# A change to a kernel

A Trainium2 kernel in Tile. Each change is traced through the code before it is run; then its result is given, and at the end why.

## The inputs

From the reference program:

~~~python
D_MODEL = 1024
BATCH = 1
SEQ = 256
DEPTH = 2
CHUNK = 64
N_MEM = 256
HEAD_DIM = 64
MIX_WIDTH = (D_MODEL * 3) // 4
N_MIX_HEADS = MIX_WIDTH // HEAD_DIM
MEM_WIDTH = D_MODEL - MIX_WIDTH
N_MEM_HEADS = MEM_WIDTH // HEAD_DIM
D_FF = 2816
DECAY_LORA = 64
AAA_LORA = 64
GATE_LORA = 128
Q_BLOCK = 128
N_MIXERS = 2
N_RWKV = (DEPTH + 1) // 2
N_SB = DEPTH // 2
ALPHA = (2 * DEPTH) ** 0.25
BETA = (8 * DEPTH) ** -0.25
LN_EPS = 1e-5
LNX_EPS = 64e-5
RWKV_SHIFT = 3 * MIX_WIDTH + DECAY_LORA + AAA_LORA + GATE_LORA
RWKV_IN = RWKV_SHIFT + MEM_WIDTH
SB_IN = 3 * MIX_WIDTH + MEM_WIDTH
kernel_name = "hybrid_rwkv7_stickbreak_macaron_deepnorm"
_drawn_inputs = setup_inputs
def setup_inputs(seed: int = 0) -> dict:
    key = jax.random.key(seed)
    ks = jax.random.split(key, 32)
    f32 = jnp.float32
    d, f, c = D_MODEL, D_FF, MIX_WIDTH
    def nrm(k, shape, scale):
        return jax.random.normal(k, shape, f32) * scale
    return {
        "x": nrm(ks[0], (BATCH, SEQ, d), 1.0),
        "mem": nrm(ks[1], (BATCH, N_MEM, d), 1.0),
        "ffn1_w_gate": nrm(ks[2], (DEPTH, d, f), d ** -0.5),
        "ffn1_w_up": nrm(ks[3], (DEPTH, d, f), d ** -0.5),
        "ffn1_w_down": nrm(ks[4], (DEPTH, f, d), BETA * f ** -0.5),
        "ffn2_w_gate": nrm(ks[5], (DEPTH, d, f), d ** -0.5),
        "ffn2_w_up": nrm(ks[6], (DEPTH, d, f), d ** -0.5),
        "ffn2_w_down": nrm(ks[7], (DEPTH, f, d), BETA * f ** -0.5),
        "ln_g": 1.0 + nrm(ks[8], (DEPTH, 3, d), 0.02),
        "ln_b": nrm(ks[9], (DEPTH, 3, d), 0.02),
        "w_out": nrm(ks[10], (DEPTH, d, d), BETA * d ** -0.5),
        "w_mem_kv": nrm(ks[11], (d, 2 * MEM_WIDTH), d ** -0.5),
        "rwkv_w_in": nrm(ks[12], (N_RWKV, d, RWKV_IN), d ** -0.5),
        "rwkv_mu": jax.random.uniform(ks[13], (N_RWKV, RWKV_SHIFT), f32),
        "rwkv_w0": jax.random.uniform(ks[14], (N_RWKV, c), f32, -6.0, -1.0),
        "rwkv_w_up": nrm(ks[15], (N_RWKV, DECAY_LORA, c), 0.1 * DECAY_LORA ** -0.5),
        "rwkv_a0": nrm(ks[16], (N_RWKV, c), 0.5),
        "rwkv_a_up": nrm(ks[17], (N_RWKV, AAA_LORA, c), 0.5 * AAA_LORA ** -0.5),
        "rwkv_g_up": nrm(ks[18], (N_RWKV, GATE_LORA, c), GATE_LORA ** -0.5),
        "rwkv_k_k": 1.0 + nrm(ks[19], (N_RWKV, c), 0.1),
        "rwkv_k_a": 1.0 + nrm(ks[20], (N_RWKV, c), 0.1),
        "rwkv_r_k": nrm(ks[21], (N_RWKV, N_MIX_HEADS, HEAD_DIM), 0.1),
        "rwkv_lnx_g": 1.0 + nrm(ks[22], (N_RWKV, c), 0.02),
        "rwkv_lnx_b": nrm(ks[23], (N_RWKV, c), 0.02),
        "sb_w_in": nrm(ks[24], (N_SB, d, SB_IN), d ** -0.5),
    }
def setup_inputs(seed=0):
    import zlib
    import numpy as np
    out = dict(_drawn_inputs(seed))
    spreads = {}
    factors = {'rwkv_w_up': 8.0,
     'rwkv_k_k': 5.52,
     'rwkv_k_a': 3.299,
     'rwkv_lnx_g': 27.489,
     'rwkv_lnx_b': 74.033,
     'mem': 2.807,
     'rwkv_r_k': 4.077}
    for name, (base, spread) in spreads.items():
        noise = np.random.default_rng([zlib.crc32(name.encode()), seed]).standard_normal(out[name].shape)
        drawn = base * np.exp(spread * noise) if base else spread * noise
        out[name] = __import__('jax').numpy.asarray(drawn.astype(out[name].dtype))
    for name, factor in factors.items():
        out[name] = (out[name] * factor).astype(out[name].dtype)
    return out
~~~

## The kernel

This version passes the check below. Parts that the changes do not touch are left out, as marked.

~~~python
import heapq
import math
import random
from contextlib import contextmanager
from itertools import chain
import numpy as np
import concourse.bass as bass
import concourse.tile as tile
from concourse import mybir
from concourse._compat import with_exitstack
F32 = mybir.dt.float32
F32R = mybir.dt.float32r
I32 = mybir.dt.int32
AF = mybir.ActivationFunctionType
ALU = mybir.AluOpType
AX = mybir.AxisListType
PSUM = bass.MemoryType.PSUM
P = 128
D = 1024
KT = D // P
SEQ = 256
NHALF = SEQ // P
DEPTH = 2
C = 64
HD = 64
MIX = 768
NT = MIX // P
NH = MIX // HD
MEMW = 256
NMH = MEMW // HD
DFF = 2816
FC = 256
NFC = DFF // FC
ALPHA = (2 * DEPTH) ** 0.25
LN_EPS = 1e-5
LNX_EPS = 64e-5
SHIFT = 2560
NEG = -1e30
NRAW = 10
NHI = 9
NLO = 9
HEAD = 1
LAGS = ((5, 8), (4, 8))
FIRST = 2
PRE = (0, 3)
RW = dict(p0=0, p1=0, p2=0, p3=0, p4=0, lb=0, sub=14, rb=0.5, kq=1, nat=0.5, dy=4, dt=2, c0=1.0, c1=1, c2=1.5, c3=2, t0=0, t1=10)
SB = dict(z0=3.0, z1=0, ln=2.0, e0=1.0, e1=1.5, o=6.0)
HOLD = (2, 4)
TAIL = (2, 2)
AHEAD = dict(PE=0.0, DVE=200.0, ACT=0.0)
WAIT = 10.7565
SWITCH = 192.08
SHY = 1000.0
BOOST = 18.0075
BESIDE = (True, False)
WHOLE = (((0, 1, 2, 3, 4, 5, 6, 8, 9, 10), (0, 1, 2, 4, 5, 6, 7, 8, 9)), ((), ()))
LINE = 16
MEMTAG = "gu"
PARTED = (1,)
ORDERS = ((0, 1, 2, 3), (3, 0, 1, 2), (3, 0, 1, 2), (3, 0, 1, 2))
BLK = 16
_LEVELS = [16, 32]
def _constants():
    i = np.arange(P)
    c, s = i // C, i % C
    t = np.arange(C)
    cols = {}
    cols["ident"] = np.eye(P)
    tri = np.zeros((P, 2, C + 1))
    for cc in range(2):
        tri[:, cc, :] = (c[:, None] == cc) & (s[:, None] <= np.arange(C + 1)[None, :] - 1)
    cols["tric"] = (-math.exp(-0.5) * tri).reshape(P, -1)
    mqr = np.stack([t[None, :] > s[:, None], t[None, :] >= s[:, None]], 1)
    cols["mqr"] = mqr.reshape(P, -1)
    lv = []
    for b in _LEVELS:
        lv.append((s[:, None] // (2 * b) == t[None, :] // (2 * b)) & (s[:, None] // b % 2 == 1) & (t[None, :] // b % 2 == 0))
    cols["lvl"] = np.stack(lv, 1).reshape(P, -1)
    cols["quad"] = s[:, None] // 32 == np.arange(2)[None, :]
    cols["lane"] = i[:, None] % 32 // BLK == np.arange(2)[None, :]
    cols["tri"] = (i[:, None] >= i[None, :])
    cols["ones"] = np.ones((P, P))
    cols["neg"] = np.where(i[:, None] < i[None, :], 0.0, NEG)
    rk = np.zeros((P, NT, NH))
    for j in range(NT):
        for p in range(2):
            rk[p * HD:(p + 1) * HD, j, 2 * j + p] = 1.0
    cols["hsel"] = rk.reshape(P, -1)
    where, off, arrs = {}, 0, []
    for n, a in cols.items():
        a = np.asarray(a, dtype=np.float32).reshape(P, -1)
        where[n] = (off, off + a.shape[1])
        off += a.shape[1]
        arrs.append(a)
    return np.ascontiguousarray(np.concatenate(arrs, 1)), where
_CONST, _WHERE = _constants()
class Op:
    __slots__ = ("i", "eng", "calls", "took", "lag", "after", "opens", "closes", "pri", "func", "port", "left", "ready",
                 "end", "users", "kb", "turns", "mode", "share", "spent", "fine", "parts", "round", "places", "ways")
class Engine_:
    def __init__(self, plan, name, real):
        self.plan, self.name, self.real = plan, name, real
    def __getattr__(self, method):
        return lambda *a, **k: self.plan.add(self.name, getattr(self.real, method), method, a, k)
SETS = (("Exp", "Tanh"), ("Sigmoid", "Tanh"), ("Ln",), ("Silu", "Tanh"))
LINK = 45.0
AGAIN = 32.0
LAND = 3200.0
WINDOW = 3413.0
ROUNDS = 24
SHAKES = (0.0, 100.0, 300.0)
PATIENCE = 8
SEED = 144
TURN = 47040.0
class Plan:
    def __init__(self, nc):
        self.real = nc
        self.ops, self.seen, self.slots, self.tag_of = [], {}, {}, {}
        self.bias, self.groups, self.lead, self.pools, self.size, self.buffer = 0.0, {}, {}, {}, {}, {}
        self.tensor, self.vector, self.scalar, self.gpsimd, self.sync = (
            Engine_(self, n, getattr(nc, r)) for n, r in
            (("PE", "tensor"), ("DVE", "vector"), ("ACT", "scalar"), ("POOL", "gpsimd"), ("SP", "sync")))
        self.index, self.bundle = {}, None
    @contextmanager
    def together(self):
        self.bundle = []
        yield
        o, self.bundle = self.bundle[0], None
        self.close(o)
    def close(self, o):
        o.turns = [j for j, real in o.after.items() if not real]
        o.after = list(o.after)
        if o.eng != "PE":
            return
        free, t, work = {}, 0.0, 0.0
        for took, places, share in o.parts:
            t = max([t] + [free.get(x, 0.0) for x in places])
            free.update((x, t + took) for x in places)
            work += took * share
        o.took = max(free.values())
        o.share = min(1.0, work / o.took)
    def slot(self, pool, shape, dtype, tag, name, bufs):
        handle = bass.PSumTensorHandle if pool.name == "ps" else bass.SBTensorHandle
        tile = handle(name, list(shape), dtype)[:]
        key = pool.name, tag
        self.tag_of[name] = key
        self.pools[key] = pool
        self.slots[key] = max(bufs, self.slots.get(key, 0))
        self.size[key] = max(-(-int(np.prod(shape[1:])) // LINE) * LINE, self.size.get(key, 0))
        return tile
    def region(self, ap):
        step = ap.ap[0][0]
        p0, f0 = divmod(ap.offset, step) if step else (0, ap.offset)
        dims = tuple((s, n) for s, n in ap.ap[1:] if n > 1 and s)
        key = (f0, dims)
        if key not in self.index:
            idx = np.array([f0])
            for s, n in dims:
                idx = (idx[:, None] + s * np.arange(n)[None, :]).ravel()
            self.index[key] = idx
        return p0 // 32, (p0 + ap.ap[0][1] - 1) // 32 + 1, self.index[key]
    def add(self, eng, fn, method, a, k, either=False):
        if self.bundle and eng == "PE":
            o = self.bundle[0]
# ... lines 165 to 181 left out
    def copy(self, dst, src, scale=None):
        k = {} if scale is None else dict(scale=scale)
        o = self.add("ACT", self.real.scalar.activation, "activation", (dst, src, AF.Copy), k, True)
        act = o.calls, o.took, o.lag, o.port
        if scale is None:
            call = self.real.vector.tensor_copy, (dst, src), {}
        else:
            call = self.real.vector.tensor_scalar, (dst, src, scale, None, ALU.mult), {}
        o.eng = "DVE"
        ptr = [(scale, False)] if isinstance(scale, bass.AP) else []
        self.price(o, "tensor_scalar", [(dst, True), (src, False)] + ptr, *call[1:])
        o.ways = dict(ACT=act, DVE=([call], o.took, o.lag, o.port))
        self.take(o, "ACT")
        return o
    @staticmethod
    def take(o, eng):
        o.eng = eng
        o.calls, o.took, o.lag, o.port = o.ways[eng]
    def touch(self, o, x, w):
# ... lines 201 to 209 left out
        if not st["ops"] and name in self.tag_of:
            key = self.tag_of[name]
            self.in_turn((key, key[0] in ("tmp", "ps") and self.bias < 0.0), o)
        elif st["ops"] and name in self.tag_of and st["ops"][0] != o.i:
            dep.setdefault(st["ops"][0], False)
        if not st["ops"] or st["ops"][-1] != o.i:
            st["ops"].append(o.i)
# ... lines 217 to 251 left out
        else:
            st["reads"].append((o.i, q0, q1, idx))
    def in_turn(self, key, o):
        g = self.groups.setdefault(key, [])
        if not g or g[-1] != o.i:
            g.append(o.i)
    def price(self, o, method, aps, a, k):
        free = lambda x: int(np.prod([n for _, n in x.ap[1:]])) if len(x.ap) > 1 else 1
        sb = lambda x: x.space != PSUM
        o.func, o.port, o.kb = None, False, 0.0
        outs = [x for x, w in aps if w]
        ins = [x for x, w in aps if not w]
# ... lines 264 to 311 left out
    def order(self, given=()):
# ... lines 313 to 342 left out
        def offer(o):
            for e in o.ways or (o.eng,):
                avail[e].append(o)
# ... lines 346 to 349 left out
        def earliest(o):
            t = o.ready
            for key, n in o.places:
                f = free[key]
                if len(f) < n:
                    return None
                t = max(t, f[0][0] if n == 1 else sorted(f)[n - 1][0])
            return t
        while done < len(ops):
# ... lines 359 to 382 left out
            def rank(x):
                t, o = x
                p = o.pri + (t - t_e) * WAIT
                if e == "ACT" and o.func and o.func not in SETS[table]:
                    p += SWITCH
                if e == "PE" and o.mode != mode and mode != (False, False):
                    p += TURN
                return p
# ... lines 391 to 526 left out
    def issue(self, tc):
        order = self.improve()
        real, kind = {}, {}
        def at(x):
            if not isinstance(x, bass.AP) or x.tensor.name not in self.tag_of:
                return x
            key = self.tag_of[x.tensor.name]
            t = real[key, self.buffer[x.tensor.name]]
            width, own = self.size[key], int(np.prod(x.tensor.shape[1:]))
            p0, f0 = divmod(x.offset, own)
            y = bass.AP(t.tensor, p0 * width + f0, [[width, x.ap[0][1]]] + [list(d) for d in x.ap[1:]])
            return y if x.dtype == t.dtype else y.bitcast(x.dtype)
        with tc.manual_schedule():
            for _, _, o in order:
                for x in (x for _, a, k in o.calls for x in chain(a, k.values())):
                    if isinstance(x, bass.AP) and x.tensor.name in o.opens:
                        key = self.tag_of[x.tensor.name]
                        place = key, self.buffer[x.tensor.name]
                        if kind.get(place) != x.tensor.dtype:
                            kind[place] = x.tensor.dtype
                            real[place] = self.pools[key].tile([P, self.size[key]], x.tensor.dtype, bufs=1,
# ... lines 548 to 551 left out
def kernel_body(ctx, tc, const, x, mem, f1g, f1u, f1d, f2g, f2u, f2d, ln_g, ln_b, w_out, w_mem_kv,
                      rw_in, r_mu, r_w0, r_wup, r_a0, r_aup, r_gup, r_kk, r_ka, r_rk, r_lng, r_lnb, sb_in, out):
    nc = Plan(tc.nc)
    pool = lambda name, **k: ctx.enter_context(tc.tile_pool(name=name, bufs=1, **k))
    cp, wp, xp, mp, tp_, psp = (pool("const"), pool("w"), pool("x"), pool("mix"), pool("tmp"), pool("ps", space=PSUM))
    uid = [0]
    def nm(s):
        uid[0] += 1
        return f"{s}_{uid[0]}"
    def new(pool, shape, dtype, tag, name, bufs=1):
        return nc.slot(pool, shape, dtype, tag, nm(name), bufs)
    def ps(tag):
        return new(psp, [P, 512], F32, tag, "ps", 2)
    cst = cp.tile([P, _CONST.shape[1]], F32, tag="cst", name="cst")
    nc.in_turn("load", nc.sync.dma_start(cst[:, :P], const[:, :P]))
    K_ = lambda n: cst[:, _WHERE[n][0]:_WHERE[n][1]]
    ident = K_("ident")
# ... lines 569 to 571 left out
    def bc(ap, axis, shape):
        return ap.unsqueeze(axis).to_broadcast(shape)
    def half_sl(hf):
        return slice(hf * P, (hf + 1) * P)
    def piece(shape, *srcs):
        n = int(np.prod(shape))
# ... lines 578 to 581 left out
        m = shape[-1] // len(srcs)
        made = [nc.sync.dma_start(v(raw)[..., i * m:(i + 1) * m], src) for i, src in enumerate(srcs)]
        for o in made:
            nc.in_turn("load", o)
        first = nc.scalar.activation(hi, raw, AF.Copy)
        nc.in_turn("hi", first)
        made.append(nc.vector.tensor_sub(lo, raw, hi.bitcast(F32)))
        nc.in_turn("lo", made[-1])
        nc.lead.update((o.i, first.i) for o in made + [first])
        return v(hi), v(lo)
    def cols_pieces(w, c0, n, order=None):
        wv = w.rearrange("(k p) c -> p k c", p=P)
        m = D // n
        res = []
        for i in order or range(KT // m):
            h, l = piece((m, n), wv[:, i * m:(i + 1) * m, c0:c0 + n])
            res += [(i * m + j, h[:, j], l[:, j]) for j in range(m)]
        return res
    def mm3(o, sh, sl, wh, wl, start, stop):
        with nc.together():
            nc.tensor.matmul(o, sh, wh, start=start, stop=False)
            nc.tensor.matmul(o, sh, wl, start=False, stop=False)
            nc.tensor.matmul(o, sl, wh, start=False, stop=stop)
    def cols_mm(o, xT, pieces):
        for i, (k, h, l) in enumerate(pieces):
            mm3(o, xT[0][:, k], xT[1][:, k], h, l, i == 0, i == KT - 1)
            yield
    def split_T(src_ps, dst, j0, n):
        hi, lo = dst
        sp = src_ps[:, :n * P].rearrange("p (k t) -> p k t", t=P)
        nc.scalar.activation(hi[:, j0:j0 + n], sp, AF.Copy)
        nc.vector.tensor_sub(lo[:, j0:j0 + n], sp, hi[:, j0:j0 + n].bitcast(F32))
    def to_T(src, dst, j0, n):
        for g in range(0, n, 4):
            m = min(4, n - g)
            pt = ps("tp")
            with nc.together():
                for i in range(m):
                    nc.tensor.transpose(pt[:, i * P:(i + 1) * P], src[:, (g + i) * P:(g + i + 1) * P], ident)
            split_T(pt, dst, j0 + g, m)
    xTt = [xp.tile([P, KT, SEQ], F32R, tag=n, name=n) for n in ("xTh", "xTl")]
    def half_T(hf):
        return tuple(t[:, :, half_sl(hf)] for t in xTt)
    def load_gb(g, b):
        res = []
        for v in (g, b):
            res.append(new(wp, [P, D], F32, "raw", "gb", NRAW))
            nc.in_turn("load", nc.sync.dma_start(res[-1], v.partition_broadcast(P)))
        return res
    def rsqrt(dst, a, n):
        t = new(tp_, [P, NH], F32, "nw", "nw", 2)[:, :n]
        nc.vector.tensor_scalar(dst.bitcast(I32), a.bitcast(I32), -0.5, float(0x5F3759DF - 2 ** 22 - 2 ** 30), ALU.mult, ALU.add)
        for _ in range(3):
            if n == 1:
                nc.vector.scalar_tensor_tensor(t, dst, dst, a, ALU.mult, ALU.mult)
            else:
                nc.vector.tensor_tensor(t, dst, dst, ALU.mult)
                nc.vector.tensor_tensor(t, t, a, ALU.mult)
            nc.vector.scalar_tensor_tensor(dst, t, 1.5, dst, ALU.add, ALU.mult)
    def layer_norm(xt, banks, scale, eps, gb):
# ... lines 642 to 644 left out
        for n in range(2):
            sl = slice(n * 512, (n + 1) * 512)
            nc.vector.scalar_tensor_tensor(xt[:, sl], xt[:, sl], scale, banks[n], ALU.mult, ALU.add)
            nc.vector.bn_stats(st[:, n], xt[:, sl])
# ... lines 649 to 651 left out
        for n in range(2):
            sl = slice(n * 512, (n + 1) * 512)
            nc.vector.scalar_tensor_tensor(xt[:, sl], xt[:, sl], mv[:, 0:1], g[:, sl], ALU.subtract, ALU.mult)
            nc.vector.scalar_tensor_tensor(xt[:, sl], xt[:, sl], mv[:, 2:3], b[:, sl], ALU.mult, ALU.add)
    xs = [None] * NHALF
    xT = [half_T(hf) for hf in range(NHALF)]
    acc = [None] * NHALF
    todo = [0] * NHALF
    def open_acc(hf):
        acc[hf] = [ps(f"acc{hf}"), ps(f"acc{hf}")]
    def turn_x(hf):
        to_T(xs[hf], xT[hf], 0, KT)
    def chain_work(f):
        def g(*a, **k):
            nc.bias -= BOOST
            r = f(*a, **k)
            nc.bias += BOOST
            return r
        return g
    def chain_steps(gen):
        while True:
            nc.bias -= BOOST
            try:
                n = next(gen)
            except StopIteration:
                nc.bias += BOOST
                return
            nc.bias += BOOST
            yield n
    @chain_work
    def norm(hf, scale, eps, gb, last=False):
        layer_norm(xs[hf], acc[hf], scale, eps, gb)
        if last:
            for n in range(2):
                nc.sync.dma_start(out[0, half_sl(hf), n * 512:(n + 1) * 512], xs[hf][:, n * 512:(n + 1) * 512])
        else:
            turn_x(hf)
    def ffn_block(w, c, halves, beside, whole):
        gv, uv, dv = (m.rearrange("(k p) c -> p k c", p=P) for m in w)
        fs = slice(c * FC, (c + 1) * FC)
        gu = [piece((2, 2 * FC), *(v[:, 2 * g:2 * g + 2, fs] for v in (gv, uv))) for g in range(4)]
        if whole:
            dn = [new(wp, [P, D], F32, "raw", "raw", NRAW) for _ in range(2)]
            for q, t in enumerate(dn):
                nc.in_turn("load", nc.sync.dma_start(t, dv[:, 2 * c + q, :]))
        else:
            dn = [piece((D,), dv[:, 2 * c + q, :]) for q in range(2)]
        state = {}
        for hf in halves:
            if todo[hf] == 0:
                open_acc(hf)
                todo[hf] = NFC
            state[hf] = todo[hf] == NFC, todo[hf] == 1
            todo[hf] -= 1
        def down(hf, *h):
            first, last = state[hf]
            for f, n in ((0, 0), (1, 0), (0, 1), (1, 1)) if last else ((0, 0), (0, 1), (1, 0), (1, 1)):
                sl = slice(n * 512, (n + 1) * 512)
                start, stop = first and f == 0, last and f == 1
                if whole:
                    yield nc.tensor.matmul(acc[hf][n], h[0][:, f], dn[f][:, sl], start=start, stop=stop)
                else:
                    yield mm3(acc[hf][n], h[0][:, f], h[1][:, f], dn[f][0][:, sl], dn[f][1][:, sl], start, stop)
        def gated(dst, g, u):
            if beside:
                nc.scalar.activation(dst, g, AF.Tanh, scale=0.5)
                nc.vector.scalar_tensor_tensor(dst, dst, 1.0, g, ALU.add, ALU.mult)
                nc.vector.scalar_tensor_tensor(dst, dst, 0.5, u, ALU.mult, ALU.mult)
            else:
                nc.scalar.activation(dst, g, AF.Silu)
                nc.vector.tensor_tensor(dst, dst, u, ALU.mult)
# ... lines 723 to 729 left out
        for hf in halves:
            hs[hf] = new(tp_, [P, FC], F32, "ta", "h", 2)
            gated(hs[hf], o[hf][:, :FC], o[hf][:, FC:])
        def turn_h():
            res = []
            for hf in halves:
                if whole:
                    hT = new(tp_, [P, 2, P], F32, "tb", "hT", 2)
                    nc.copy(hT, turned(hs[hf], 0, 2))
                    res.append(down(hf, hT))
                else:
                    hT = new(tp_, [P, 2, 2, P], F32R, "tb", "hT", 2)
                    to_T(hs[hf], (hT[:, 0], hT[:, 1]), 0, 2)
                    res.append(down(hf, hT[:, 0], hT[:, 1]))
            return res
        return turn_h
    memKT = cp.tile([P, 2, SEQ], F32, tag="memKT", name="memKT")
    memV = cp.tile([P, 2, MEMW], F32, tag="memV", name="memV")
    def memory_kv():
        rows = [new(wp, [P, D], F32, "raw", "mem", NRAW) for _ in range(NHALF)]
        for hf, mt in enumerate(rows):
            nc.in_turn("load", nc.sync.dma_start(mt, mem[0, half_sl(hf), :]))
        o = [ps("gu") for _ in range(NHALF)]
        for g in range(2):
            mT = [new(wp, [P, D], F32R, t, "mT", n).rearrange("p (s k t) -> p s k t", s=NHALF, t=P) for t, n in (("hi", NHI), ("lo", NLO))]
            for hf, mt in enumerate(rows):
                to_T(mt[:, g * 512:(g + 1) * 512], [t[:, hf] for t in mT], 0, 4)
            for k, h, l in cols_pieces(w_mem_kv, 0, 512, (2 * g, 2 * g + 1)):
                for hf in range(NHALF):
                    mm3(o[hf], mT[0][:, hf, k % 4], mT[1][:, hf, k % 4], h, l, k == 0, k == KT - 1)
                yield
        for hf in range(NHALF):
            mk = new(tp_, [P, MEMW], F32, "ta", "mk", 2)
            nc.copy(mk, o[hf][:, :MEMW])
            nc.copy(memV[:, hf], o[hf][:, MEMW:])
            pt = ps("tp")
            with nc.together():
                for j in range(2):
                    nc.tensor.transpose(pt[:, j * P:(j + 1) * P], mk[:, j * P:(j + 1) * P], ident)
            nc.copy(memKT[:, :, half_sl(hf)], pt[:, :2 * P].rearrange("p (j t) -> p j t", t=P))
    def mem_attention(hf, mqT, tag=None):
        tag = tag or f"acc{hf}"
        rs = new(tp_, [P, 3, NMH], F32, "rs", "rs", 2)
        banks = [ps(tag).rearrange("p (j m) -> p j m", j=2) for p in range(2)]
        rows = [slice(p * HD, (p + 1) * HD) for p in range(2)]
        with nc.together():
            for j in range(2):
                for p, pr in enumerate(rows):
                    nc.tensor.matmul(banks[p][:, j], mqT[pr, j], memKT[pr, j], start=True, stop=True)
        turned_e = []
        for p, scv in enumerate(banks):
            two = slice(2 * p, 2 * p + 2)
            nc.vector.tensor_reduce(rs[:, 0, two], scv, AX.X, ALU.max, negate=True)
            e = new(tp_, [P, 2, SEQ], F32, "ta", "e", 2)
            for j in range(2):
                nc.scalar.activation(e[:, j], scv[:, j], AF.Exp, bias=rs[:, 0, 2 * p + j:2 * p + j + 1],
                                     accum_out=rs[:, 1, 2 * p + j:2 * p + j + 1])
            nc.vector.reciprocal(rs[:, 2, two], rs[:, 1, two])
            for j in range(2):
                nc.copy(e[:, j], e[:, j], rs[:, 2, 2 * p + j:2 * p + j + 1])
            pt = ps("tp")
            with nc.together():
                for j in range(2):
                    for m in range(2):
                        i = 2 * j + m
                        nc.tensor.transpose(pt[:, i * P:(i + 1) * P], e[:, j, m * P:(m + 1) * P], ident)
            turned_e.append(new(tp_, [P, 2, 2, P], F32, "tb", "eT", 2))
            nc.copy(turned_e[-1], pt.rearrange("p (j m t) -> p j m t", j=2, m=2))
        o = ps(tag)
        ov = o[:, :MEMW].rearrange("p (j t) -> p j t", j=2)
        with nc.together():
            for j in range(2):
                for m in range(2):
                    for p, pr in enumerate(rows):
                        h = 2 * j + p
                        nc.tensor.matmul(ov[pr, j], memV[:, m, h * HD:(h + 1) * HD], turned_e[p][:, j, m], start=m == 0, stop=m == 1)
        split_T(o, xT[hf], NT, 2)
    def sl(n, shape=None, dtype=F32):
        return new(mp, shape or [P, MIX], dtype, n, n)
    def project(hf, w, c0, n):
        a = ps("gu")
        run(cols_mm(a[:, :n], xT[hf], cols_pieces(w, c0, n)))
        t = new(tp_, [P, n], F32, "ta", "pn", 2)
        nc.copy(t, a[:, :n])
        return t
    def turned(src, i0, n):
        pt = ps("tp")
        with nc.together():
            for i in range(n):
                nc.tensor.transpose(pt[:, i * P:(i + 1) * P], src[:, (i0 + i) * P:(i0 + i + 1) * P], ident)
        return pt[:, :n * P].rearrange("p (i t) -> p i t", t=P)
    R = {}
    def rwkv_constants():
        vrow = new(tp_, [44, P], F32, "ta", "vrow", 2)
        for r0, n, src in ((0, 20, r_mu), (20, 6, r_a0), (26, 6, r_kk), (32, 6, r_ka)):
            nc.in_turn("load", nc.sync.dma_start(vrow[r0:r0 + n], src[0].rearrange("(a b) -> a b", b=P)))
        nc.in_turn("load", nc.sync.dma_start(vrow[38:44], r_rk[0].rearrange("(a c) b -> a (c b)", c=2)))
        gup = new(cp, [P, MIX], F32, "gup", "gup")
        nc.in_turn("load", nc.sync.dma_start(gup, r_gup[0]))
        vc = cp.tile([P, 44], F32, tag="vc", name="vc")
        pt = ps("tp")
        nc.tensor.transpose(pt[:, :44], vrow, ident[:44, :44])
        nc.copy(vc, pt[:, :44])
        for n, a, b in (("mu", 0, 20), ("a0", 20, 26), ("k_k", 26, 32), ("k_a", 32, 38), ("r_k", 38, 44)):
            R[n] = vc[:, a:b]
        rkb = cp.tile([P, NT, NH], F32, tag="rkb", name="rkb")
        nc.vector.tensor_tensor(rkb, hsel, bc(R["r_k"], 2, [P, NT, NH]), ALU.mult)
        S = new(cp, [P, NT, 2, HD], F32, "S", "S")
        nc.gpsimd.memset(S, 0.0)
        lastc = cp.tile([P, 20], F32, tag="lastc", name="lastc")
        nc.gpsimd.memset(lastc, 0.0)
        R.update(gup=gup, rkb=rkb, S=S, lastc=lastc)
    def rwkv(hf, res):
# ... lines 843 to 845 left out
        wa, w0 = sl("kn"), sl("vn")
        nc.sync.dma_start(w0[0:64], r_wup[0])
        nc.sync.dma_start(w0[64:65], r_w0)
        nc.sync.dma_start(wa[64:128], r_aup[0])
        def shifted(c0, n, dest):
            pn = project(hf, rw_in[0], c0, n)
            nt = min(n, SHIFT - c0) // P
            ch0 = c0 // P
            ptv = turned(pn, 0, n // P)
            pT = new(tp_, [P, 4, P + 1], F32, "tb", "pT", 2)
            came = nc.copy(pT[:, :nt, 1:], ptv[:, :nt])
            nc.vector.tensor_copy(pT[:, :nt, 0], lastc[:, ch0:ch0 + nt]).after.append(came.i)
            if hf < NHALF - 1:
                nc.vector.tensor_copy(lastc[:, ch0:ch0 + nt], pT[:, :nt, P])
            d = pn.rearrange("p (i t) -> p i t", t=P)
# ... lines 861 to 863 left out
            if nt < n // P:
                mq = new(mp, [P, 2, P], F32, "mq", "mq")
                nc.copy(mq, ptv[:, nt:n // P], 0.125)
                return mq
        zl = sl("zl", [P, 2, P])
        mq = shifted(2304, 512, lambda i: zl[:, i])
        yield "p"
        zw = sl("Tt", [P, P])
# ... lines 872 to 903 left out
        yield "p0"
        pc = new(mp, [P, NT, 2], F32, "pc", "pc")
        nc.vector.tensor_copy(pc, e1[:, :, :, C])
        cv4 = lambda t: t.rearrange("p j (c t) -> p j c t", c=2)
# ... lines 908 to 929 left out
        with nc.together():
            for j in range(NT):
                for p, c in ((0, 0), (1, 1), (1, 0), (0, 1)):
                    cs = slice(c * C, (c + 1) * C)
                    nc.tensor.matmul(b_[c][p * HD:(p + 1) * HD, j], rn[cs, 1, 2 * j + p:2 * j + p + 1].to_broadcast([C, HD]),
                                     ident[cs, cs], start=True, stop=True)
        for c in range(2):
            cs = slice(c * C, (c + 1) * C)
            for dst in (qr[:, :, 0, cs], bt[:, :, cs]):
                nc.vector.tensor_mul(dst, dst, b_[c])
# ... lines 940 to 952 left out
        for j in range(NT):
            nc.tensor.matmul(b_[:, :NH], rk[:, j], R["rkb"][:, j], start=j == 0, stop=j == NT - 1)
        bon = new(mp, [P, NH], F32, "bo", "bo")
        nc.vector.tensor_copy(bon, b_[:, :NH])
        yield "p4"
        shifted(1792, 512, lambda i: zv[:, 2 + i])
        if hf == 0:
            res.append(mq)
        else:
            mem_attention(hf, mq)
        def nat(src, dst):
            for j0, n in ((0, 4), (4, 2)):
                pt = ps("tp")
                with nc.together():
                    for i in range(n):
                        nc.tensor.transpose(pt[:, i * P:(i + 1) * P], src[:, j0 + i], ident)
                nc.copy(dst[:, j0 * P:(j0 + n) * P], pt[:, :n * P])
# ... lines 970 to 973 left out
        V = hv(v)
# ... lines 975 to 978 left out
        RB = hv(sl("RB"))
        Sk = sl("Sk", [P, NH, 2, C])
        L = hv(sl("L"))
        k5 = Sk.rearrange("q (j p) x d -> q j p x d", p=2)
        tg = iter([ac, "tp"] * 40)
        def narrow(a, b):
            banks = [ps(next(tg))[:, :384].rearrange("q (j t) -> q j t", j=NT) for _ in range(2)]
            with nc.together():
                for j in range(NT):
                    for p, c in ((0, 0), (1, 1), (1, 0), (0, 1)):
                        pr, cs = slice(p * HD, (p + 1) * HD), slice(c * C, (c + 1) * C)
                        nc.tensor.matmul(banks[p][cs, j], a(pr, j, cs), b(pr, j, cs), start=True, stop=True)
            yield from enumerate(banks)
# ... lines 992 to 1010 left out
        nc.vector.transpose(X, Dd)
        X3 = v4(X, False)
        nc.copy(Lb, X3[:, :, 0:BLK], lane[:, 0:1])
        nc.vector.scalar_tensor_tensor(Lb, X3[:, :, BLK:], lane[:, 1:2], Lb, ALU.mult, ALU.add)
# ... lines 1015 to 1027 left out
        w8 = tmp[:, :hb8 * hb8].rearrange("p (i j) -> p i j", i=hb8)
        lo8, hi8 = slice(0, hb8), slice(hb8, BLK)
        nc.vector.tensor_tensor(terms, bc(Lb[:, lo8, hi8].rearrange("p k i -> p i k"), 2, cube),
                                bc(Tn[:, lo8, lo8].rearrange("p k j -> p j k"), 1, cube), ALU.mult)
# ... lines 1032 to 1036 left out
        for x, view in enumerate(("p i j -> p j i", "p i j -> p i j")):
            xv = v4(Xs[x], False)
            nc.copy(xv[:, :, 0:BLK], Tn.rearrange(view), lane[:, 0:1])
            nc.copy(xv[:, :, BLK:], Tn.rearrange(view), lane[:, 1:2])
        def put_back(x, scratch, dst):
            nc.vector.transpose(scratch, x)
            sv = v4(scratch, True)[:, :, :, :NH]
            for b in range(2):
                src = sv[:, :, b].rearrange("p s h -> p h s")
                nc.copy(dst[:, :, BLK * b:BLK * b + BLK], src, quad[:, 0:1])
                nc.copy(dst[:, :, 32 + BLK * b:32 + BLK * b + BLK], src, quad[:, 1:2])
# ... lines 1048 to 1050 left out
        for g in range(2):
            js = slice(3 * g, 3 * g + 3)
            banks = [ps(next(tg))[:, :384].rearrange("q (i x t) -> q i x t", i=3, x=2) for _ in range(2)]
            with nc.together():
                for i in range(3):
                    for p, c in ((0, 0), (1, 1), (1, 0), (0, 1)):
                        pr, cs = slice(p * HD, (p + 1) * HD), slice(c * C, (c + 1) * C)
                        nc.tensor.matmul(banks[p][cs, i], kt[pr, 3 * g + i, cs], qr[pr, 3 * g + i, :, cs], start=True, stop=True)
            for p, sv in enumerate(banks):
# ... lines 1060 to 1066 left out
        T = hv(sl("T"))
# ... lines 1068 to 1071 left out
        for l in range(len(_LEVELS)):
# ... lines 1073 to 1075 left out
            def product(a, b, g, tag):
                sv = ps(tag)[:, :384].rearrange("q (i t) -> q i t", i=6)
                with nc.together():
                    for i in range(6):
                        for c in range(2):
                            cs = slice(c * C, (c + 1) * C)
                            nc.tensor.matmul(sv[cs, i], a[cs, 6 * g + i], b[cs, 6 * g + i], start=True, stop=True)
                return sv
            for g in range(2):
                gs = slice(6 * g, 6 * g + 6)
                tag = (ac, "tp")[g]
                y = product(Lm, Tt, g, tag)
                nc.copy(Y[:, gs], y)
                yield "dy"
            for g in range(2):
                gs = slice(6 * g, 6 * g + 6)
                tag = (ac, "tp")[g]
                if not lastl:
# ... lines 1094 to 1103 left out
        lb = hv(sl("lb"))
        nc.sync.dma_start(lb, r_lnb[0].partition_broadcast(P).rearrange("p (h d) -> p h d", d=HD))
        nc.vector.tensor_tensor(lb, lb, hb, ALU.add)
        nc.vector.tensor_tensor(lb, lb, hv(gate), ALU.mult)
        lg = hv(sl("T"))
        nc.sync.dma_start(lg, r_lng[0].partition_broadcast(P).rearrange("p (h d) -> p h d", d=HD))
        nc.vector.tensor_tensor(lg, lg, hv(gate), ALU.mult)
        X, U, o = hv(sl("L")), hv(sl("Lm")), hv(sl("Y"))
        six = lambda tag: [ps(tag)[:, :384].rearrange("q (i t) -> q i t", i=6) for _ in range(2)]
        both = [slice(c * C, (c + 1) * C) for c in range(2)]
        xb, Ov = six("tp"), six(ac)
        with nc.together():
            for i in range(NH):
                for cs in both:
                    nc.tensor.matmul(xb[i // 6][cs, i % 6], Sk[cs, i, 0], V[cs, i], start=i % 6 == 0, stop=i % 6 == 5)
        nc.copy(X[:, 0:6], xb[0])
        nc.copy(X[:, 6:12], xb[1])
        with nc.together():
            for i in range(NH):
                for cs in both:
                    nc.tensor.matmul(Ov[i // 6][cs, i % 6], Sk[cs, i, 1], V[cs, i], start=i % 6 == 0, stop=False)
        yield "c0"
        for c, cs in enumerate(both):
            first = hf == 0 and c == 0
            if not first:
                xs = six("tp")
                with nc.together():
                    for j in range(NT):
                        for p in range(2):
                            pr = slice(p * HD, (p + 1) * HD)
                            nc.tensor.matmul(xs[p][cs, j], qr[pr, j, 0, cs], S[pr, j, p], start=True, stop=True)
                for p in range(2):
                    nc.vector.tensor_tensor(par(X)[cs, :, p], par(X)[cs, :, p], xs[p][cs], ALU.add)
            yield "c1"
            ub = six("tp")
            with nc.together():
                for i in range(NH):
                    nc.tensor.matmul(ub[i // 6][cs, i % 6], Tt[cs, i], X[cs, i], start=True, stop=True)
                    if c == 1:
                        nc.tensor.matmul(Ov[i // 6][both[0], i % 6], RB[both[0], i], U[both[0], i], start=False, stop=i % 6 == 5)
            nc.copy(U[cs, 0:6], ub[0][cs], -1.0)
            nc.copy(U[cs, 6:12], ub[1][cs], -1.0)
            if not first:
                with nc.together():
                    for j in range(NT):
                        nc.tensor.matmul(Ov[j // 3][cs, 2 * (j % 3):2 * (j % 3) + 2].rearrange("q h d -> q (h d)"), qr[:, j, 1, cs],
                                         S[:, j].rearrange("p a d -> p (a d)"), start=False, stop=False)
            yield "c2"
            if not (hf == NHALF - 1 and c == 1):
                for g in range(2):
                    sb = ps("tp")
                    for a, b in ((kn, V), (bn, U)):
                        with nc.together():
                            for i in range(6):
                                pr = slice(i % 2 * HD, (i % 2 + 1) * HD)
                                h = 6 * g + i
                                nc.tensor.matmul(sb[pr, i // 2 * HD:(i // 2 + 1) * HD], a[cs, h * HD:(h + 1) * HD], b[cs, h],
                                                 start=a is kn and i < 2, stop=a is bn and i >= 4)
                    for p in range(2):
                        pr = slice(p * HD, (p + 1) * HD)
                        st = S[pr, 3 * g:3 * g + 3, p]
                        nc.vector.tensor_tensor(st, st, sb[pr, :3 * HD].rearrange("q (i d) -> q i d", i=3), ALU.add)
                        nc.vector.tensor_tensor(st, st, bc(pc[pr, 3 * g:3 * g + 3, c], 2, [HD, 3, HD]), ALU.mult)
                    yield "c3"
        with nc.together():
            for i in range(NH):
                nc.tensor.matmul(Ov[i // 6][both[1], i % 6], RB[both[1], i], U[both[1], i], start=False, stop=i % 6 == 5)
        hs = new(tp_, [P, 2, NH], F32, "hs", "hs", 2)
        sqo = hv(sl("L"))
        for g in range(2):
            gs = slice(6 * g, 6 * g + 6)
            nc.scalar.activation(sqo[:, gs], Ov[g], AF.Square)
            nc.vector.tensor_tensor(o[:, gs], Ov[g], lg[:, gs], ALU.mult)
            nc.vector.tensor_reduce(hs[:, 0, gs], sqo[:, gs], AX.X, ALU.add)
        nc.vector.tensor_scalar(hs[:, 0], hs[:, 0], -0.5 / HD, -0.5 * LNX_EPS, ALU.mult, ALU.add)
        yield "t0"
        rsqrt(hs[:, 1], hs[:, 0], NH)
        for g in range(2):
            gs = slice(6 * g, 6 * g + 6)
            nc.vector.tensor_tensor(o[:, gs], o[:, gs], bc(hs[:, 1, gs], 2, [P, 6, HD]), ALU.mult)
            nc.vector.tensor_tensor(o[:, gs], o[:, gs], lb[:, gs], ALU.add)
        yield "t1"
        res.append(o.rearrange("p h d -> p (h d)"))
    B = {}
    def stick(hf, res):
        ac = f"acc{hf}"
        qT = sl("bn", [P, NT, P])
        if hf == 0:
            kT = new(cp, [P, NT, P], F32, "S", "kT0")
            V = new(cp, [P, MIX], F32, "gup", "V0")
        else:
            kT, V = sl("kn", [P, NT, P]), sl("vn")
        B[hf] = kT, V
        t = project(hf, sb_in[0], 2048, 512)
        nc.copy(V[:, 512:768], t[:, 0:256])
        mq = new(mp, [P, 2, P], F32, "mq", "mq")
        nc.copy(mq, turned(t, 2, 2), 0.125)
        yield "p"
        t = project(hf, sb_in[0], 0, 512)
        nc.copy(qT[:, 0:4], turned(t, 0, 4), 0.125)
        yield "p"
        t = project(hf, sb_in[0], 512, 512)
        tv = turned(t, 0, 4)
        nc.copy(qT[:, 4:6], tv[:, 0:2], 0.125)
        nc.copy(kT[:, 0:2], tv[:, 2:4])
        yield "p"
        t = project(hf, sb_in[0], 1024, 512)
        nc.copy(kT[:, 2:6], turned(t, 0, 4))
        yield "p"
        t = project(hf, sb_in[0], 1536, 512)
        nc.copy(V[:, 0:512], t)
        yield "p"
        mem_attention(hf, mq)
        zs, sps, parts, first, logs = {}, {}, {}, [], []
        tri = {F32: (K_("tri"), K_("ones"))}
        if hf in PARTED:
            t = new(cp, [P, 2, P], F32R, "tri", "tri")
            nc.copy(t, cst[:, _WHERE["tri"][0]:_WHERE["ones"][1]].rearrange("p (a b) -> p a b", a=2))
            tri[F32R] = t[:, 0], t[:, 1]
        v3 = lambda t: t.rearrange("q (i t) -> q i t", i=3)
        for si, ts in enumerate(range(hf, -1, -1)):
            zm = zs[ts] = sl("qr" if si == 0 else "Sk", [P, 4, 384])
            sps[ts] = [sl(n, [P, 2, 384]) for n in (("L", "Lm") if si == 0 else ("T", "Tt"))]
            for jg in range(2):
                banks = [ps(ac) for _ in range(2)]
                with nc.together():
                    for i in range(3):
                        for p in range(2):
                            pr, j = slice(p * HD, (p + 1) * HD), 3 * jg + i
                            nc.tensor.matmul(banks[p][:, i * P:(i + 1) * P], B[ts][0][pr, j], qT[pr, j], start=True, stop=True)
                for p, z in enumerate(banks):
                    g = 2 * jg + p
                    if ts == hf:
                        nc.vector.tensor_tensor(v3(zm[:, g]), v3(z[:, :384]), bc(K_("neg"), 1, [P, 3, P]), ALU.add)
                    else:
                        nc.copy(zm[:, g], z[:, :384])
                    yield "z0"
                e, zz = sps[ts][jg], zm[:, 2 * jg:2 * jg + 2]
                nc.scalar.activation(e, zz, AF.Abs)
                first.append(nc.scalar.activation(e, e, AF.Exp, scale=-1.0).i)
                yield "z1"
        for ts in zs:
            for jg in range(2):
                e, zz = sps[ts][jg], zs[ts][:, 2 * jg:2 * jg + 2]
                logs.append(nc.scalar.activation(e, e, AF.Ln, bias=1.0))
                logs[-1].after += first
                nc.vector.scalar_tensor_tensor(e, zz, 0.0, e, ALU.max, ALU.add)
                parts[ts, jg] = (e,)
                if hf in PARTED and ts == hf:
                    parts[ts, jg] = hi, lo = [sl(n, [P, 2, 384], F32R) for n in (("RB", "Y"), ("g", "lb"))[jg]]
                    nc.copy(hi, e)
                    nc.vector.tensor_sub(lo, e, hi.bitcast(F32))
            yield "ln"
        for ts in zs:
            for g in range(4):
                zm = zs[ts][:, g]
                cu = ps("tp")
                sums = [(tri[x.dtype][0], x[:, g % 2]) for x in parts[ts, g // 2]]
                if ts != hf:
                    sums += [(tri[x.dtype][1], x[:, g % 2]) for x in parts[hf, g // 2]]
                with nc.together():
                    for n, (m, x) in enumerate(sums):
                        nc.tensor.matmul(cu[:, :384], m, x, start=n == 0, stop=n == len(sums) - 1)
                nc.vector.tensor_sub(zm, zm, cu[:, :384])
                nc.scalar.activation(zm, zm, AF.Exp).after += [o.i for o in logs]
                yield "e0"
                yield "e1"
        tss = sorted(zs)
        for g in range(2):
            o = ps(ac)
            ov = o[:, :384].rearrange("p (i t) -> p i t", i=3)
            yield "o"
            with nc.together():
                for i in range(3):
                    for ts in tss:
                        for p in range(2):
                            h = 6 * g + 2 * i + p
                            nc.tensor.matmul(ov[p * HD:(p + 1) * HD, i], B[ts][1][:, h * HD:(h + 1) * HD],
                                             zs[ts][:, 2 * g + p, i * P:(i + 1) * P], start=ts == tss[0], stop=ts == tss[-1])
            split_T(o, xT[hf], 3 * g, 3)
        res.append(None)
    def mixed_out(hf, y, w, last=3):
        t = xT[hf]
        if y is not None:
            to_T(y, t, 0, NT)
        open_acc(hf)
        for n in range(2):
            yield from cols_mm(acc[hf][n], t, cols_pieces(w, n * 512, 512, ORDERS[last]))
    def run(*gens):
        for g in gens:
            for _ in g:
                pass
    def alternate(main, fill, steps):
        due = 0.0
        n = next(main, None)
        while n is not None:
            due += steps.get(n, 0)
            while due >= 1.0:
                next(fill, None)
                due -= 1.0
            n = next(main, None)
        run(fill)
    def spread(solo, shared):
        seq = [((i + 0.5) / len(solo[1]), c, [solo[0]]) for i, c in enumerate(solo[1])]
        seq += [((i + 0.49) / len(shared), c, range(NHALF)) for i, c in enumerate(shared)]
        return [(c, h) for _, c, h in sorted(seq, key=lambda t: t[0])]
    def blocks(w, seq, beside=False, whole=()):
        waiting = []
        for c, halves in seq:
            hidden = yield from ffn_block(w, c, halves, beside, c in whole)
            yield from chain(*waiting)
            waiting = hidden()
        yield from chain(*waiting)
    def solo(hf, cs):
        return [(c, [hf]) for c in cs]
    for hf in range(NHALF):
        xs[hf] = xp.tile([P, D], F32, tag=f"x{hf}", name=nm("x"))
        nc.in_turn("load", nc.sync.dma_start(xs[hf], x[0, half_sl(hf), :]))
        turn_x(hf)
    for i in range(DEPTH):
        mixer, steps = ((rwkv, RW), (stick, SB))[i % 2]
        last = i == DEPTH - 1
        lag1, lag2 = LAGS[i]
        w = f1g[i], f1u[i], f1d[i]
        if i == 0:
            seq = spread((0, range(lag1)), range(lag1, NFC))
            run(blocks(w, seq[:2]))
            nc.in_turn("load", nc.sync.dma_start(cst[:, P:], const[:, P:]))
            run(blocks(w, seq[2:4]))
            rwkv_constants()
            gb = ln_g[i, 0], ln_b[i, 0]
            run(blocks(w, seq[4:]))
        else:
            run(blocks(w, solo(0, range(FIRST))))
            gb = ln_g[i, 0], ln_b[i, 0]
            run(blocks(w, spread((0, range(FIRST, lag1)), range(lag1, NFC))))
        norm(0, 2.0 * ALPHA, 4.0 * LN_EPS, gb)
        mixed = []
        run(blocks(w, solo(1, range(HEAD)), BESIDE[0], WHOLE[i][0]))
        alternate(chain_steps(mixer(0, mixed)), blocks(w, solo(1, range(HEAD, lag1)), True, WHOLE[i][0]), steps)
        norm(1, 2.0 * ALPHA, 4.0 * LN_EPS, gb)
        gb = ln_g[i, 1], ln_b[i, 1]
        w = f2g[i], f2u[i], f2d[i]
        second = chain_steps(mixer(1, mixed))
        for _ in range(PRE[i]):
            next(second)
        if i == 0:
            run(memory_kv())
            mem_attention(0, mixed.pop(0), MEMTAG)
        run(chain_steps(mixed_out(0, mixed[0], w_out[i], i)))
        norm(0, ALPHA, LN_EPS, gb)
        alternate(second, blocks(w, solo(0, range(lag2 - HOLD[i])), True, WHOLE[i][1]), steps)
        run(chain_steps(mixed_out(1, mixed[1], w_out[i])), blocks(w, solo(0, range(lag2 - HOLD[i], lag2)), BESIDE[1], WHOLE[i][1]))
        norm(1, ALPHA, LN_EPS, gb)
        gb = ln_g[i, 2], ln_b[i, 2]
        run(blocks(w, spread((1, range(TAIL[i], lag2)), range(lag2, NFC))))
        norm(0, 2.0 * ALPHA, 4.0 * LN_EPS, gb, last)
        run(blocks(w, solo(1, range(TAIL[i]))))
        norm(1, 2.0 * ALPHA, 4.0 * LN_EPS, gb, last)
    nc.issue(tc)
_INS = ["x", "mem", "ffn1_w_gate", "ffn1_w_up", "ffn1_w_down", "ffn2_w_gate", "ffn2_w_up", "ffn2_w_down",
        "ln_g", "ln_b", "w_out", "w_mem_kv", "rwkv_w_in", "rwkv_mu", "rwkv_w0", "rwkv_w_up", "rwkv_a0",
        "rwkv_a_up", "rwkv_g_up", "rwkv_k_k", "rwkv_k_a", "rwkv_r_k", "rwkv_lnx_g", "rwkv_lnx_b", "sb_w_in"]
def kernel(**inputs):
    import concourse.bacc as _bacc
    from concourse.bass_utils import run_bass_kernel_spmd as _run
    nc = _bacc.Bacc("TRN2", target_bir_lowering=False, num_devices=1)
    arrays, args = {"in_const_dram": _CONST}, []
    args.append(nc.dram_tensor("in_const_dram", _CONST.shape, F32, kind="ExternalInput").ap())
    for name in _INS:
        a = np.ascontiguousarray(inputs[name])
        arrays[f"in_{name}_dram"] = a
        args.append(nc.dram_tensor(f"in_{name}_dram", a.shape, mybir.dt.from_np(a.dtype), kind="ExternalInput").ap())
    args.append(nc.dram_tensor("out_0_dram", (1, SEQ, D), F32, kind="ExternalOutput").ap())
    with tile.TileContext(nc) as tc:
        kernel_body(tc, *args)
    r = _run(nc, [arrays], core_ids=[0])
    return r.results[0]["out_0_dram"]
~~~

## The check

Each version is built for the chip and then run in the instruction-level simulator with its race detector on. The run must end, and the outputs must be finite and agree with the reference within bounds. A version can fail by a data race, a semaphore race, a deadlock, NaN or inf, wrong values, a read of memory that it has not written, or a refusal by the build. The simulator fills memory that was never written with NaN and refuses most reads of bytes that still belong to an earlier tile. Tile gives a tile its slot at its first write; tiles of one tag take their slots in the order in which the code first writes them, while other ready work may be reordered; a deadlock over slots is found when the kernel is built.

## Change 1, to the kernel above

~~~diff
--- before.py
+++ after.py
@@ -57,6 +57,9 @@
 LINE = 16
 MEMTAG = "gu"
 PARTED = (1,)
+LATE = False
+XPARTS = 2
+XLATE = 1
 ORDERS = ((0, 1, 2, 3), (3, 0, 1, 2), (3, 0, 1, 2), (3, 0, 1, 2))
 BLK = 16
 _LEVELS = [16, 32]
@@ -1194,11 +1197,6 @@
         else:
             kT, V = sl("kn", [P, NT, P]), sl("vn")
         B[hf] = kT, V
-        t = project(hf, sb_in[0], 2048, 512)
-        nc.copy(V[:, 512:768], t[:, 0:256])
-        mq = new(mp, [P, 2, P], F32, "mq", "mq")
-        nc.copy(mq, turned(t, 2, 2), 0.125)
-        yield "p"
         t = project(hf, sb_in[0], 0, 512)
         nc.copy(qT[:, 0:4], turned(t, 0, 4), 0.125)
         yield "p"
@@ -1210,10 +1208,6 @@
         t = project(hf, sb_in[0], 1024, 512)
         nc.copy(kT[:, 2:6], turned(t, 0, 4))
         yield "p"
-        t = project(hf, sb_in[0], 1536, 512)
-        nc.copy(V[:, 0:512], t)
-        yield "p"
-        mem_attention(hf, mq)
         zs, sps, parts, first, logs = {}, {}, {}, [], []
         tri = {F32: (K_("tri"), K_("ones"))}
         if hf in PARTED:
@@ -1242,6 +1236,16 @@
                 nc.scalar.activation(e, zz, AF.Abs)
                 first.append(nc.scalar.activation(e, e, AF.Exp, scale=-1.0).i)
                 yield "z1"
+        t = project(hf, sb_in[0], 2048, 512)
+        nc.copy(V[:, 512:768], t[:, 0:256])
+        mq = new(mp, [P, 2, P], F32, "mq", "mq")
+        nc.copy(mq, turned(t, 2, 2), 0.125)
+        yield "p"
+        t = project(hf, sb_in[0], 1536, 512)
+        nc.copy(V[:, 0:512], t)
+        yield "p"
+        if not LATE:
+            mem_attention(hf, mq)
         for ts in zs:
             for jg in range(2):
                 e, zz = sps[ts][jg], zs[ts][:, 2 * jg:2 * jg + 2]
@@ -1269,6 +1273,8 @@
                 yield "e0"
                 yield "e1"
         tss = sorted(zs)
+        if LATE:
+            mem_attention(hf, mq)
         for g in range(2):
             o = ps(ac)
             ov = o[:, :384].rearrange("p (i t) -> p i t", i=3)
@@ -1316,10 +1322,13 @@
         yield from chain(*waiting)
     def solo(hf, cs):
         return [(c, [hf]) for c in cs]
-    for hf in range(NHALF):
+    def load_x(hf):
         xs[hf] = xp.tile([P, D], F32, tag=f"x{hf}", name=nm("x"))
-        nc.in_turn("load", nc.sync.dma_start(xs[hf], x[0, half_sl(hf), :]))
+        for n in range(XPARTS):
+            sl = slice(n * D // XPARTS, (n + 1) * D // XPARTS)
+            nc.in_turn("load", nc.sync.dma_start(xs[hf][:, sl], x[0, half_sl(hf), sl]))
         turn_x(hf)
+    load_x(0)
     for i in range(DEPTH):
         mixer, steps = ((rwkv, RW), (stick, SB))[i % 2]
         last = i == DEPTH - 1
@@ -1327,7 +1336,9 @@
         w = f1g[i], f1u[i], f1d[i]
         if i == 0:
             seq = spread((0, range(lag1)), range(lag1, NFC))
-            run(blocks(w, seq[:2]))
+            run(blocks(w, seq[:XLATE]))
+            load_x(1)
+            run(blocks(w, seq[XLATE:2]))
             nc.in_turn("load", nc.sync.dma_start(cst[:, P:], const[:, P:]))
             run(blocks(w, seq[2:4]))
             rwkv_constants()
~~~

### Trace

1. Hunks in the diff's order.
 - Three constants: `LATE = False`, `XPARTS = 2`, `XLATE = 1`.
 - `stick`: the projections at columns 2048 (`V[:, 512:768]`, `mq`) and 1536 (`V[:, 0:512]`) and `mem_attention(hf, mq)` leave the front. Tags involved: `hi`, `lo`, `raw`, `gu`, `ta`, `tp`, `tb`, `rs`, `mq`, `acc{hf}`, and `gup` or `vn` for `V`.
 - They come back after the `z0`/`z1` loop and before the `ln` loop, with attention under `if not LATE`.
 - A second call `if LATE: mem_attention(hf, mq)` after `tss = sorted(zs)`.
 - The x loop becomes `load_x(hf)`: two DMAs of [128, 512] into `xs[hf]`, then `turn_x(hf)`. Only `load_x(0)` is called before the depth loop.
 - For i = 0, `seq[:2]` is split into `seq[:XLATE]`, `load_x(1)`, `seq[XLATE:2]`.
 Left out or partly left out, among others: add, ffn_block, improve, issue, layer_norm, order, piece, price, shifted, touch.

2. Constants. `LATE` is False, so exactly one `mem_attention` per `stick` call is traced. `XPARTS = 2` gives slices 0:512 and 512:1024, which cover D = 1024. `XLATE` is used only as an index into `seq`.

3. Moved projections: does the z loop read anything they used to write? The loop reads `B[ts][0]`, which is `kT`, and `qT`. `kT[:, 0:2]` is written after the 512 projection and `kT[:, 2:6]` after the 1024 projection; `qT[:, 0:4]` and `qT[:, 4:6]` after the 0 and 512 projections. All of these stay ahead of the loop. `V` is first read at `B[ts][1][:, h * HD:(h + 1) * HD]` in the last loop, after both V copies, which together cover 0:768. For hf = 1, `B[0][1]` was filled by the whole of `stick(0)`. The operands are unmoved in kind, so engine legality is unchanged.

4. Does `mem_attention` overwrite columns of xT that a projection still needs? It ends with `split_T(o, xT[hf], NT, 2)`, writing k = 6, 7. All five projections are traced before it in the new order too, so their reads precede that write. The later `split_T(o, xT[hf], 3 * g, 3)` writes k = 0..5. `mixed_out` reads k = 6, 7 first by `ORDERS[1] = (3, 0, 1, 2)`, after both writers in trace order.

5. `PRE[1] = 3`: three `next(second)` calls consume three yields of `stick(1)`. Before, they were 2048, 0, 512; now 0, 512, 1024, all `"p"`. The main generator simply resumes at the z loop inside `alternate`. `"p"` has no key in `SB`, so `steps.get(n, 0)` adds nothing.

6. Slots: can the later projections and the filler block each other? In `stick(0)` two `z0` yields advance the filler 6 times, with one `ffn_block` open. It has 4 gate/up pieces and 2 down pieces, so 6 of `NHI = 9`. A projection of n = 512 has m = 2, so 4 pieces, and gets 3 slots at once. The fourth needs a released piece: the projection's own first one after its products, or a filler piece released by a gate/up product, which has its own bank of the two `gu` banks and weights loaded earlier. The chain holds one `gu` bank for the first projection. No printed line makes the filler wait for the chain there. How `order` handles a full tag is left out, so this stays a small doubt. In `mem_attention` the two `eT` tiles take both `tb` slots, and their release needs `acc{hf}`, which the z loop has copied out; the filler accumulates in the other half's banks.

7. `logs[-1].after += first` still collects all z-loop Exps; the attention's Exps are not in either list, so no dependency circle arises. The cost is at most another table switch, which the Trainium skill's page "ScalarE: Activation LUTs" prices at about 2.7 µs.

8. `load_x`: the local `sl` shadows the outer function `sl` only inside `load_x`. `turn_x(hf)` calls `to_T(xs[hf], xT[hf], 0, KT)`, which reads all 8 column blocks, written by the two DMAs. For hf = 0 this is complete before the depth loop.

9. Who writes `xT[1]` before the first block that uses half 1? Its only writer at this stage is `turn_x(1)` inside `load_x(1)`, now traced after `run(blocks(w, seq[:XLATE]))`. So `seq[0]` must be a block of half 0 only. Compute it: `lag1 = LAGS[0][0] = 5`, and `seq = spread((0, range(5)), range(5, 11))`.
 - Solo entries: `(i + 0.5) / 5` = 0.100, 0.300, 0.500, 0.700, 0.900, halves [0].
 - Shared entries: `(i + 0.49) / 6` = 0.0817, 0.2483, 0.415, 0.5817, 0.7483, 0.915, halves `range(NHALF)`.
 Sorted by time, the first is 0.0817: block c = 5 with halves 0 and 1. The second is 0.100: c = 0, half 0.

10. Does that order reach the machine? `run(blocks(w, seq[:1]))` exhausts the generator: `ffn_block(w, 5, range(2), ...)` opens `acc[1]` as `todo[1] == 0`, and `for hf in halves` gates `o[hf]` for hf = 1, whose `gated` result is turned and fed to `down`. Its gate/up product lies in lines left out, but `o[1]` can only be half 1's product and the block takes no other activation argument, so it reads `xT[1]`. That AP exists already from `half_T`, so Python does not stop.

11. Could the scheduler repair the order? Dependencies follow trace order: a read traced first has no writer to wait for, and the later `split_T` write into `xT[1]` at best becomes a write after a read. The planner can then issue those matmuls with no link to the x load of half 1. `xTt` has no other writer for columns 128:256, and this is the first use in the kernel. Those bytes are never written when read, on every order that respects the trace. In the old code both `turn_x` calls stood ahead of the depth loop, which is what closed this.

12. Weighing. The stick move appears sound. The certain fault is `seq[0]` being the shared block, read before `load_x(1)`. The first manifestation is a read of never-written SBUF in the half-1 products of block 5; the simulator's NaN fill would give NaN afterwards if the read itself were not refused, and NaN is therefore the second candidate. Forecast: failure by unwritten read.

Verdict before the run: it reads memory that it has not written, or goes out of bounds (chance of passing: 4 in 100).

### Result

The version read memory that it had not written, or went out of bounds.

~~~text
RuntimeError: Attempt to read data for sbuf tensor xTh_74 (id: 7) accessed memory that's uninitialized
~~~

## Trying a fix

Steps 9 to 11 found it: `xTh_74` in the message is the high part of `xTt`, read by block 5 for half 1 before `load_x(1)`. A repair must put a half-0 block first; swapping the first two entries keeps the late load and `XLATE = 1`.

~~~diff
--- before.py
+++ after.py
@@ -1337,4 +1337,5 @@
         if i == 0:
             seq = spread((0, range(lag1)), range(lag1, NFC))
+            seq[0], seq[1] = seq[1], seq[0]
             run(blocks(w, seq[:XLATE]))
             load_x(1)
~~~

Block 0 now runs alone on half 0, then `load_x(1)` fills `xT[1]`, then block 5 reads both halves. `todo` is counted in trace order, so each half still starts its accumulation on its own first block, and all eleven blocks remain. The sum's order for half 0 changes only in rounding. The moved projections in `stick`, whose slots pass through the left-out `order`, were perhaps not reached before and are the main remaining risk. Chance of passing: 87 in 100.

The patched version passed the check.

The run confirms that with block 0 ahead of `load_x(1)` the unwritten read is gone, and that the moved `stick` lines pass with it; the patched version was not run on a chip. The patch cures the fault and keeps the late load, giving up only block 5's first place. "A repair must put a half-0 block first" is too strong: `XLATE = 0` would also load half 1 first, without the delay. That block 5 is the reader rests on left-out lines.

## Why change 1 failed

This rule decides the case: a matmul's read of its operands must find written bytes, and in Tile a write traced later cannot supply them. In the passing kernel, the loop ending in `turn_x(hf)` ran for both halves before the depth loop, so any order of `seq` found both halves of `xT` written.

A chip would be harmed too (not run): by the code, the products would take leftover SBUF contents, and block 5's share of `acc[1]` would be wrong.

The trace in hindsight. Step 9 decided it by sorting `spread`; steps 10 and 11 carried it to the read.

Step 6 is false in "two `z0` yields advance the filler 6 times": `yield "z0"` stands inside `for p, z in enumerate(banks)`, so `stick(0)` yields it four times, 12 advances. Its "one `ffn_block` open" is then a guess.

Step 11 is false in "no other writer for columns 128:256": `norm(1, ...)`, `mem_attention`, `stick` and `mixed_out` write them later. None precedes block 5.

Step 7 has no support for "at most another table switch": no printed line keeps the attention's `Exp` calls from falling between the `Ln` calls, so the number of switches is open.

Step 10 inferred the reader, because the product's lines are left out; the message supports the tensor. Step 6's slot doubt did not come true in the patched version, which keeps the `stick` move and passed the build and simulator.

To carry over. When a load is moved between slices of a computed schedule, evaluate the first entries of that schedule and check that none traced before the load uses the half it fills.
